# A change to a kernel

A Trainium2 kernel in Tile. Each change is traced through the code before it is run; then its result is given, and at the end why.

## The inputs

From the reference program:

~~~python
D_MODEL = 1024
BATCH = 1
SEQ = 256
DEPTH = 2
GRID_W = 64
HEAD_DIM = 64
POOL_WIDTH = D_MODEL // 4
POOL_WINDOWS = (2, 4, 8, 16)
POOL_GROUP = POOL_WIDTH // len(POOL_WINDOWS)
RWKV_WIDTH = D_MODEL // 4
RWKV_HEADS = RWKV_WIDTH // HEAD_DIM
DECAY_LORA = 32
AAA_LORA = 32
GATE_LORA = 64
GN_EPS = 64e-5
RWKV_IN = 3 * RWKV_WIDTH + 2 * DECAY_LORA + 2 * AAA_LORA + GATE_LORA
ATTN_WIDTH = D_MODEL // 2
ATTN_HEADS = ATTN_WIDTH // HEAD_DIM
ATTN_KV_HEADS = ATTN_HEADS // 4
ATTN_KV_WIDTH = ATTN_KV_HEADS * HEAD_DIM
Q_BLOCK = 128
ROPE_THETA = 10000.0
QK_EPS = 1e-6
IN_WIDTH = POOL_WIDTH + RWKV_IN + ATTN_WIDTH + 2 * ATTN_KV_WIDTH
N_GROUPS = 4
EXPERTS_PER_GROUP = 8
N_EXPERTS = N_GROUPS * EXPERTS_PER_GROUP
TOP_K = 2
EXPERT_HIDDEN = D_MODEL // 2
MOE_BLOCK = 256
DEEPNORM_ALPHA = float((2 * DEPTH) ** 0.25)
DEEPNORM_BETA = float((8 * DEPTH) ** -0.25)
LN_EPS = 1e-5
kernel_name = "hybrid_pool_rwkv7_axialgqa_hiermoe_encoder"
~~~

The reference program's inputs, by name, type and shape:

~~~text
x: float32 [1, 256, 1024]
w_in: float32 [2, 1024, 1984]
mu_prev: float32 [2, 960]
mu_next: float32 [2, 960]
pool_w: float32 [2, 4, 64, 64]
pool_scale: float32 [2, 256]
rw_w0: float32 [2, 2, 256]
rw_w_up: float32 [2, 2, 32, 256]
rw_a0: float32 [2, 2, 256]
rw_a_up: float32 [2, 2, 32, 256]
rw_g_up: float32 [2, 64, 256]
rw_k_k: float32 [2, 256]
rw_k_a: float32 [2, 256]
rw_r_k: float32 [2, 4, 64]
rw_gn_g: float32 [2, 256]
rw_gn_b: float32 [2, 256]
q_norm: float32 [2, 64]
k_norm: float32 [2, 64]
w_o: float32 [2, 1024, 1024]
ln1_g: float32 [2, 1024]
ln1_b: float32 [2, 1024]
router_group: float32 [2, 1024, 4]
router_group_b: float32 [2, 4]
router_expert: float32 [2, 1024, 32]
router_expert_b: float32 [2, 32]
exp_gate: float32 [2, 32, 1024, 512]
exp_up: float32 [2, 32, 1024, 512]
exp_down: float32 [2, 32, 512, 1024]
ln2_g: float32 [2, 1024]
ln2_b: float32 [2, 1024]
~~~

## The kernel

This version passes the check below. Parts that the changes do not touch are left out, as marked.

~~~python
import math
from contextlib import ExitStack
import concourse.bass as bass
import concourse.tile as tile
from concourse import mybir
from concourse._compat import with_exitstack
F32 = mybir.dt.float32
F32R = mybir.dt.float32r
I32 = mybir.dt.int32
U32 = mybir.dt.uint32
AF = mybir.ActivationFunctionType
OP = mybir.AluOpType
AX = mybir.AxisListType
DEPTH = 2
T = 256
D = 1024
HD = 64
NE = 32
CH = 32
NQ = NE // 4
ALPHA = float((2 * DEPTH) ** 0.25)
KAPPA = math.exp(-0.5)
LN_EPS = 1e-5
GN_EPS = 64e-5
QK_EPS = 1e-6
NCP = 36
C_UP = NCP
C_GUP = C_UP + 512
C_PW = C_GUP + 256
C_RT = C_PW + 128
C_BR = C_RT + 320
C_LN = C_BR + 40 + 256
C_TOT = C_LN + 32
K_ID, K_BLK, K_TRI, K_AM = 0, 128, 256, 384
K_LN = K_AM + 256
K_L16 = K_LN + 32
K_I32 = K_L16 + 128
K_BM = K_I32 + 32
K_IOTA = K_BM + 2
K_COS = K_IOTA + 64
K_SIN = K_COS + 128
K_TOT = K_SIN + 128
AHEADS = [3, 3, 3, 3, 4, 2, 2, 3, 3, 3, 3, 3, 3, 2, 1, 0] + [7] * 16
LAG = 10
LOW = [1, 1] + [0] * 14 + [1] * 8 + [0] * 8
RING = 22
RB = 9
START = 9
OVQ = 1
FLIGHT = 22
LN_COLS0 = 704
LN_COLS = 832
VARIANT = [0, 1, 1, 0]
LOX = [1, 1, 0, 1]
PRE = 2
WARM_END = [0, 0, 0, 3, 3, 4, 0, 3]
SETS_SIG = "sigmoid_and_others"
SETS_EXP = "natural_log_exp_and_others"
SETS_SILU = "silu_and_others"
@with_exitstack
def tile_encoder(ctx: ExitStack, tc: tile.TileContext, x_tok, x_t, w_a0, w_a1, w_b0, w_b1, w_o,
                 cols, ln_rows, consts, rcnt, e_w, out):
    nc = tc.nc
    V, A, G, PE = nc.vector, nc.scalar, nc.gpsimd, nc.tensor
    PSUM = bass.MemoryType.PSUM
    cp = ctx.enter_context(tc.tile_pool(name="const", bufs=1))
    wp = ctx.enter_context(tc.tile_pool(name="ring", bufs=RING))
    xp = ctx.enter_context(tc.tile_pool(name="x", bufs=2))
    mp = ctx.enter_context(tc.tile_pool(name="work", bufs=1))
    pp = ctx.enter_context(tc.tile_pool(name="psum", bufs=1, space=PSUM))
    ctx.enter_context(tc.manual_schedule())
    def x8(name):
        return xp.tile([128, 2, D], F32, name=name, tag="x8", bufs=2)
    warm = [iter(())]
    def keep_warm(ps, n=None):
        for _ in range(next(warm[0], 0) if n is None else n):
            PE.matmul(ps.rearrange("p (a t) -> p a t", a=4), lhsT=zero,
                      rhs=zero.rearrange("p (a t) -> p a t", a=1).to_broadcast([128, 4, 128]),
                      start=True, stop=True, skip_group_check=True)
        return ps
    def bank(name):
        return keep_warm(pp.tile([128, 512], F32, name=name, tag="r", bufs=5))
    def bankc(name):
        return keep_warm(pp.tile([128, 512], F32, name=name, tag="c", bufs=3))
    def slab(dt=F32):
        return wp.tile([128, 2048], dt, name="w", tag="w", bufs=RING)
    def slabs2(dt=F32):
        return [slab(dt) for _ in range(2)]
    def ring(src, k=8):
        n = src.shape[-1] // 2
        w = []
        for h in range(2):
            t_ = slab()[:, :n]
            nc.sync.dma_start(out=t_, in_=src[:, n * h:n * h + n])
            w.append(t_.rearrange("p (k n) -> p k n", k=k // 2))
        return lambda i: w[i // (k // 2)][:, i % (k // 2)]
    def mixer_slabs():
        return [slabs2() for _ in range(4)], slabs2(F32R), slabs2(F32R)
    def load_cols(l, E):
        P = E[3][0][:, 0:C_TOT]
        nc.sync.dma_start(out=P, in_=cols[l])
        return P
    E, EX, EB = mixer_slabs()
# ... lines 104 to 109 left out
    wa0 = [t_.rearrange("p (k n) -> p k n", k=4) for t_ in wa0]
    wa0 = (lambda w: lambda i: w[i // 4][:, i % 4])(wa0)
    P = load_cols(0, E)
    wa1 = ring(w_a1[0])
    kc = cp.tile([128, K_TOT], F32, name="kc")
    nc.sync.dma_start(out=kc, in_=consts)
    x = x8("x")
    zero = cp.tile([128, 128], mybir.dt.bfloat16, name="zero")
# ... lines 118 to 130 left out
    eps = cp.tile([128, 6], F32, name="eps")
    for n, v in enumerate((LN_EPS, GN_EPS, QK_EPS, 16.0 * math.log(2.0), -0.5, 1.0)):
        G.memset(eps[:, n:n + 1], v)
    ones = eps[:, 5:6].to_broadcast([128, 128])
    eye64 = cp.tile([128, 64], F32, name="eye64")
    slot = cp.tile([128, 2, NE], F32, name="slot")
    gate = cp.tile([128, 2, NE], F32, name="gate")
    cnt = cp.tile([1, 1], I32, name="cnt")
    cnf = cp.tile([1, 1], F32, name="cnf")
    lnc = cp.tile([128, 392], F32, name="lnc")
# ... lines 141 to 143 left out
    def acc(ps, lhsT, rhs, start=False):
        PE.matmul(ps, lhsT=lhsT, rhs=rhs, start=start, stop=True, skip_group_check=True)
    def mm(ps, lhsT, rhs, start=True, stop=True, pos=None):
        if pos is None:
            PE.matmul(ps, lhsT=lhsT, rhs=rhs, start=start, stop=stop)
        else:
            PE.matmul(ps, lhsT=lhsT, rhs=rhs, start=start, stop=stop, tile_position=pos)
    def rsqrt_act(dst, src, bias, scale=1.0):
        A.activation(dst, src, AF.Ln, bias=bias, scale=scale)
        A.activation(dst, dst, AF.Exp, scale=-0.5)
    def half(h2):
        return slice(64 * h2, 64 * h2 + 64)
    def quad(q4):
        return slice(32 * q4, 32 * q4 + 32)
    def ln_stats(v, i):
        st = tiny([128, 2, 6], "lnst", 2)
        for h in range(2):
            V.bn_stats(st[:, h], v[:, i, 512 * h:512 * h + 512])
        return ln_rstd(st)
    def ln_rstd(st):
        mv = tiny([128, 5], "lnmv", 2)
        V.bn_aggr(mv[:, 0:2], st)
        V.tensor_scalar(mv[:, 2:3], mv[:, 1:2], LN_EPS, None, op0=OP.add)
        G.tensor_tensor(mv[:, 3:4], mv[:, 2:3], eps[:, 4:5], op=OP.pow)
        return mv
    def ln_norm(v, i, mv, on_act=1):
        if on_act:
            V.scalar_tensor_tensor(mv[:, 4:5], mv[:, 0:1], -1.0, mv[:, 3:4], op0=OP.mult, op1=OP.mult)
        for h in range(on_act):
            sl = slice(512 * (1 - h), 512 * (1 - h) + 512)
            A.activation(v[:, i, sl], v[:, i, sl], AF.Identity, scale=mv[:, 3:4], bias=mv[:, 4:5])
        for h in range(2 - on_act):
            o_ = v[:, i, 512 * h:512 * h + 512]
            V.tensor_scalar(o_, o_, mv[:, 0:1], mv[:, 3:4], op0=OP.subtract, op1=OP.mult)
    def s2(shape, name):
        return mp.tile(shape, F32, name=name, tag="r", bufs=RB)
    def s1(shape, name):
        return mp.tile(shape, F32, name=name, tag="s1", bufs=3)
    def tiny(shape, name, bufs=1, dt=F32):
        return mp.tile(shape, dt, name=name, tag=name, bufs=bufs)
    def weight_blocks(EB, wA0, wA1, wo):
        EB = list(EB)
        stream = [w(k) for w in (wA0, wA1) for k in range(8)]
        stream += [wo[h](k) for h in range(2) for k in range(8)]
        ready = []
        def split(m):
            if m == 4:
                EB.extend(slabs2(F32R))
            src, t_, o = stream[m], EB[m % 8 // 2], 1024 * (m % 2)
            n = src.shape[-1]
            hi, lo = t_[:, o:o + n], t_[:, o + 512:o + 512 + n]
            A.copy(hi, src)
            (V, G)[LOW[m]].tensor_tensor(lo, src, hi.bitcast(F32), op=OP.subtract)
            return hi, lo
        def block(m, ahead=None):
            if ahead is None:
                ahead = AHEADS[m]
            while len(ready) < min(m + 1 + ahead, len(stream)):
                ready.append(split(len(ready)))
            return ready[m]
        return block
    def mixer(l, P, x, E, EX, block, wb, resid):
        def cut(t_, off, shape):
            n = math.prod(shape[1:])
            assert off % 2048 + n <= 2048
            v_ = t_[off // 2048][0:shape[0], off % 2048:off % 2048 + n]
            if len(shape) == 2:
                return v_
            ax = "abcd"[:len(shape) - 1]
            return v_.rearrange(f"p ({' '.join(ax)}) -> p {' '.join(ax)}", **{c: d for c, d in zip(ax, shape[1:])})
        E4 = [[None, E[0][1]], E[1]]
        def s4(n):
            return cut(E4[n // 4], 1024 * (n % 4), [128, 1024])
        def xw(k, t0, t1):
            return E[0][0][:, T * k + t0:T * k + t1]
        def c2(shape, n):
            return cut(E[2], 512 * n, shape)
        def col(n, rows=128):
            return P[0:rows, n:n + 1]
        def acc3(ps, l_, r_, first, last=True):
            for n, (a, b) in enumerate(((0, 0), (0, 1), (1, 0))):
                PE.matmul(ps, lhsT=l_[a], rhs=r_[b], start=first and n == 0, stop=last, skip_group_check=True)
        def xs(k, t0, t1):
            return [EX[m][:, T * k + t0:T * k + t1] for m in range(2)]
        def cols_of(b, lo, hi):
            return [v_[:, lo:hi] for v_ in b]
        c0 = tiny([128, 8], "c0")
        kac = tiny([128, 2], "kac")
        def shift(ps, dst, m, rows=128):
            A.activation(dst, ps, AF.Copy, scale=c0[0:rows, m:m + 1])
            V.scalar_tensor_tensor(dst[:, 1:], ps[:, :T - 1], col(m, rows), dst[:, 1:], op0=OP.mult, op1=OP.add)
            V.scalar_tensor_tensor(dst[:, :T - 1], ps[:, 1:], col(8 + m, rows), dst[:, :T - 1],
                                   op0=OP.mult, op1=OP.add)
        def proj_a(m, groups):
            for k in range(8):
                w = block(m + k)
                for ps, off, rows, first in groups:
                    acc3(ps, cols_of(w, off, off + rows), xs(k, 0, T), k == 0 and first)
                yield
        ypl = cut(E[3], 3072, [128, 2, T])
        rv = []
        def side():
            PW = T + 16
            rv.extend([bank("pr"), bankc("pv")])
            for _ in proj_a(8, [(rv[0][:, 0:T], 0, 128, True), (rv[0][:, T:2 * T], 128, 128, False),
                                       (rv[1][:, 0:T], 256, 128, True), (rv[1][:, T:2 * T], 384, 128, False)]):
                yield
            qn_b = P[:, C_BR + 40:C_BR + 40 + 256].rearrange("p (a d) -> p a d", a=4)
            def trig(tab, n, m):
                t_ = tiny([128, 2, 64], "gsq") if m == 3 else cut(E[1], 3696 + 128 * m, [128, 2, 64])
                G.tensor_tensor(t_, tab, qn_b[:, n:n + 1].to_broadcast([128, 2, 64]), op=OP.mult)
                return t_
            gck, gsk, gcq, gsq = trig(cosc, 2, 0), trig(sinc, 3, 1), trig(cosc, 0, 2), trig(sinc, 1, 3)
            rcn = c2([128, 2, T], 0)
            nc.scalar.dma_start(out=rcn, in_=rcnt)
            ps_p, ps_kv = bankc("pp"), bankc("kv")
            for k in range(8):
                w = wb[0](k)
                for j in range(2):
                    acc(ps_p[:, T * j:T * j + T], w[:, 128 * j:128 * j + 128], xw(k, 0, T), k == 0 and j == 0)
                for i in range(2):
                    acc(ps_kv[:, 256 * i:256 * i + 256], xw(k, 128 * i, 128 * i + 128), w[:, 256:512], k == 0 and i == 0)
                if k < 7:
                    yield
# ... lines 268 to 275 left out
            def pooling():
                for j in range(2):
# ... lines 278 to 282 left out
                    if j == 0:
                        G.tensor_tensor(sbb[64:128, 8:8 + T], sa[64:128, 7:7 + T], sa[64:128, 9:9 + T], op=OP.add)
                        G.tensor_copy(sbb[0:64, 8:8 + T], sa[0:64, 8:8 + T])
                    else:
                        G.tensor_tensor(sbb[:, 2:PW - 1], sa[:, 1:PW - 2], sa[:, 3:PW], op=OP.add)
                        G.tensor_tensor(sa[:, 4:PW - 3], sbb[:, 2:PW - 5], sbb[:, 6:PW - 1], op=OP.add)
# ... lines 289 to 295 left out
                    yield
            def rope(ps, nh, gc, gs, i, so, st):
                p4 = ps.rearrange("p (h d) -> p h d", h=nh)
                o, t2 = so.rearrange("p (h d) -> p h d", d=64), st.rearrange("p (h d) -> p h d", d=64)
                V.tensor_tensor(o, p4, gc[:, i:i + 1].to_broadcast([128, nh, 64]), op=OP.mult)
                for hf in range(2):
                    V.tensor_tensor(t2[:, :, 32 * hf:32 * hf + 32], p4[:, :, 32 - 32 * hf:64 - 32 * hf],
                                    gs[:, i:i + 1, 32 * hf:32 * hf + 32].to_broadcast([128, nh, 32]), op=OP.mult)
                G.tensor_tensor(o, o, t2, op=OP.add)
                return o
            def rms(ps, nh, name, sl):
                sq_ = sl.rearrange("p (h d) -> p h d", d=64)
                A.activation(sq_.rearrange("p h d -> p (h d)"), ps, AF.Square)
                ss = tiny([128, nh], name + "s", 2)
                V.tensor_reduce(ss, sq_, axis=AX.X, op=OP.add)
                rsqrt_act(ss, ss, eps[:, 2:3], scale=1.0 / HD)
                return ss
# ... lines 313 to 318 left out
            def q_tr(i):
                pt = bankc("pqt")
                for a in range(4):
                    PE.transpose(pt[:, 128 * a:128 * a + 128], qrs[i][:, 128 * a:128 * a + 128], ident)
                A.copy(qT[:, :, 128 * i:128 * i + 128], pt.rearrange("p (a t) -> p a t", a=4))
            ps_q = [bankc("pq") for _ in range(2)]
            pool_ops = pooling()
            for k in range(8):
# ... lines 327 to 337 left out
                if k > 2:
                    next(pool_ops, None)
                w = wb[1](k)
                for i in range(2):
                    acc(ps_q[i], xw(k, 128 * i, 128 * i + 128), w, k == 0)
                if k == 6:
                    for _ in pool_ops:
                        pass
                    pkt = bankc("pkt")
                    for n in range(2):
                        PE.transpose(pkt[:, 128 * n:128 * n + 128], krs[n].rearrange("p h d -> p (h d)"), ident)
# ... lines 349 to 359 left out
            EY = slabs2(F32R)
            yT.extend([EY[m][:, T * k:T * k + T] for m in range(2)] for k in range(8))
            for j in range(2):
                ps = bankc("pl")
# ... lines 364 to 374 left out
            def lcol(m):
                return P[:, C_LN + 8 * m:C_LN + 8 * m + 8].rearrange("p (k e) -> p k e", e=1).to_broadcast([128, 8, 40])
# ... lines 377 to 397 left out
            def norm(pr_, sm):
                V.reciprocal(sm, sm)
                for u in range(2):
                    V.tensor_scalar(pr_[:, u], pr_[:, u], sm[:, u:u + 1], None, op0=OP.mult)
            def trans(pr_, n):
                pt = bankc("ptp").rearrange("p (u s t) -> p u s t", u=2, s=2)
                for u in range(2):
                    for s in range(2):
                        PE.transpose(pt[:, u, s], pr_[:, u, 128 * s:128 * s + 128], ident)
                pT = c2([128, 2, 2, 128], 3 + n % 3)
                A.copy(pT, pt)
                return pT
            def pv(a, pts):
                po = bankc("po")
                for i in range(2):
                    for s in range(2):
                        for u in range(2):
                            mm(po[half(u), 128 * i:128 * i + 128], Va[:, s, 64 * u:64 * u + 64], pts[i][:, u, s],
                               start=(s == 0), stop=(s == 1))
                A.copy(yT[2 + a][0], po[:, 0:T])
                V.tensor_tensor(yT[2 + a][1], po[:, 0:T], yT[2 + a][0].bitcast(F32), op=OP.subtract)
# ... lines 419 to 447 left out
        def upto(n):
            while sent[0] < n:
                next(gen, None)
                sent[0] += 1
# ... lines 452 to 464 left out
        for k, _ in enumerate(pa0):
# ... lines 466 to 478 left out
        def up(q):
            ps = bank("up").rearrange("p (j t) -> p j t", j=2)
            kd, d = q // 2, q % 2
            for j in range(2):
                o = C_UP + 256 * d + 128 * j
                mm(ps[:, j], P[half(kd), o:o + 128], tw[half(kd)])
            s = s2([128, 2, T], f"sga{q}")
            for j in range(2):
                A.activation(s[:, j], ps[:, j], AF.Sigmoid, bias=col(16 + 2 * q + j))
            sga.append(s)
        def key(j):
            shift(ps2[:, T * j:T * j + T], kf[:, j], 2 + j)
            V.tensor_scalar(kk[:, j], kf[:, j], col(24 + j), None, op0=OP.mult)
        def scan(d):
            L = sga[d].rearrange("p j t -> p (j t)")
            if d == 0:
                V.tensor_tensor_scan(L, smask, L, 0.0, op0=OP.mult, op1=OP.add)
            else:
                V.tensor_tensor_scan(L[:, ::-1], smask, L[:, ::-1], 0.0, op0=OP.mult, op1=OP.add)
# ... lines 498 to 527 left out
        for d in range(2):
            L = sga[d].rearrange("p j t -> p (j t)")
# ... lines 530 to 550 left out
        V.scalar_tensor_tensor(rn, sq, 1.5, rn, op0=OP.add, op1=OP.mult)
# ... lines 552 to 554 left out
        ZR = [s4(2 * d + 1).rearrange("p (a j t) -> p a j t", a=2, j=2) for d in range(2)]
# ... lines 556 to 566 left out
        def q_of(q):
            return q // 4, (q // 2) % 2, q % 2
# ... lines 569 to 590 left out
        def rc(t_):
            return t_[:, 0:256].rearrange("p (r c) -> p c r", c=16)
# ... lines 593 to 595 left out
        def blkv(t_, m, lo_r, lo_c):
            n = 8 // m
            v_ = t_.rearrange("p (n e) -> p n e", n=n)[:, :, 16 * lo_r:16 * (lo_r + m)]
            return v_.rearrange("p n (r c) -> p n r c", c=16)[:, :, :, lo_c:lo_c + m]
        def lane_steps():
            for m in (2, 4, 8):
                n = 8 // m
                X = cut(E[1], 3632, [128, 64])[:, 0:n * m * m].rearrange("p (n i j) -> p n i j", n=n, i=m)
# ... lines 604 to 621 left out
        def chunk_prod(src, d, at):
            ps = [bank("ap").rearrange("p (q t) -> p q t", q=4) for _ in range(2)]
            for q in range(4):
                jh, i = q // 2, q % 2
                for par in range(2):
                    t0 = 128 * i + 64 * par
                    for hh in range(2):
                        mm(ps[hh][half(par), q].rearrange("p (a t) -> p a t", a=2), src[half(hh), jh, t0:t0 + 64],
                           ZR[d][half(hh), :, jh, t0:t0 + 64])
            for hh in range(2):
                V.tensor_tensor(at[:, hh].rearrange("p q a t -> p q (a t)"), ps[hh], mb[d], op=OP.mult)
                next(lanes, None)
        def to_tok(view, name, o=None):
            ps = bank("tk").rearrange("p (i n) -> p i n", i=2)
            for j in range(2):
                for i in range(2):
                    PE.transpose(ps[:, i, 128 * j:128 * j + 128], view(j, i), ident)
            o = s2([128, 2, 256], name) if o is None else o
            A.copy(o, ps)
            return o
# ... lines 642 to 653 left out
        for _ in lanes:
# ... lines 655 to 662 left out
        TA = s2([128, 16, 2, 16], "TA")
        TB = s2([128, 16, 2, 16], "TB")
        V.transpose(TA.rearrange("p q b c -> p c b q"), Tp.rearrange("p c b r -> p c (b r)"))
        V.transpose(TB.rearrange("p q b c -> p c b q"), Tp.rearrange("p c b r -> p r b c"))
        TA = TA.rearrange("p q b c -> p q (b c)")
        TB = TB.rearrange("p q b c -> p q (b c)")
        TNc = [TA[:, 0:8], TB[:, 8:16]]
        TTc = [TB[:, 0:8], TA[:, 8:16]]
        def nat(tile_, q, par):
            hh, jh, i = q_of(q)
            return tile_[half(par), i, 128 * jh + 64 * hh:128 * jh + 64 * hh + 64]
        def bank8(name):
            return bank(name).rearrange("p (q t) -> p q t", q=8)
        def b8(ap, n=64):
            return ap.rearrange("p (q t) -> p q t", q=1).to_broadcast([128, 8, n])
        def bank32(name):
            return bank(name)[:, 0:256].rearrange("p (q t) -> p q t", q=8)
        def each32(ps, lhs, rhs):
            for q in range(8):
                for qd in range(4):
                    mm(ps[quad(qd), q], lhs(q, qd), rhs(q, qd), pos=(32 * qd, 32 * qd))
        def pos_of(q):
            hh, jh, i = q_of(q)
            return 4 * i + 2 * jh + hh
# ... lines 687 to 703 left out
        def key_prod(d):
            at = s4(4 + d).rearrange("p (h q a t) -> p h q a t", h=2, q=4, a=2)
            chunk_prod(Kt[d], d, at)
            ATk[d] = at.rearrange("p h q a t -> p (h q) a t")
# ... lines 708 to 783 left out
        IN, PJ = [], []
# ... lines 785 to 809 left out
        for d in range(2):
            p2 = [bank("js").rearrange("p (j c t) -> p j c t", j=2, t=64) for _ in range(2)]
            js = [[2 * i + par for i in range(2) if 2 * i + par != order[d][3]] for par in range(2)]
            for n in range(2):
                for jh in range(2):
                    for hh in range(2):
                        for m in range(2):
                            for par in range(2):
                                if n < len(js[par]):
                                    c = js[par][n]
                                    q = 4 * hh + 2 * jh + c // 2
                                    acc(p2[par][half(hh), jh, c // 2], nat((Kn, Bn)[m][d], q, par),
                                        W2[d][half(par), q] if m else nat(Vn, q, par), n == jh == m == 0)
            for par in range(2):
                for c in js[par]:
# ... lines 825 to 828 left out
        def chain(s):
            for d in range(2):
                c = order[d][s]
                ps = bank("st").rearrange("p (j t) -> p j t", t=64)
                for jh in range(2):
                    for hh in range(2):
                        mm(ps[half(hh), jh], IN[d][half(hh), jh, c % 2], St[d][c][half(hh), jh])
                sn = late[:, 0, 0, 4 * d + 2 * s - 2:4 * d + 2 * s]
                for jh in range(2):
                    V.scalar_tensor_tensor(sn[:, jh], ps[:, jh], pall[d][:, jh, c:c + 1], PJ[d][:, jh, c],
                                           op0=OP.mult, op1=OP.add)
                St[d][order[d][s + 1]] = sn
        wkv = s2([128, 2, 4, 64], "wkv")
        def local_out(d):
            for jh in range(2):
                for i in range(2):
                    for hh in range(2):
                        q = 4 * hh + 2 * jh + i
                        for m in range(2):
                            for par in range(2):
                                acc(pya[par][half(hh), jh, i], W2[d][half(par), q] if m else nat(Vn, q, par),
                                    (ATb if m else ATk)[d][half(par), q, 1], d == jh == i == m == 0)
        pya = [bank("ya").rearrange("p (j i t) -> p j i t", j=2, t=64) for _ in range(2)]
        chain(1)
# ... lines 853 to 862 left out
        for s in range(1, 4):
            for d in range(2):
                c = order[d][s]
                for jh in range(2):
                    for hh in range(2):
                        acc(p3[half(hh), jh, c], St[d][c][half(hh), jh], HT[d][half(hh), jh, c], s == 1 and d == jh == 0)
        V.tensor_add(wkv, wkv, p3)
        upto(53)
        wk = wkv.rearrange("p j c t -> p (j c t)")
        psm = bank("gm")
        mm(psm, blk, wk)
        cen = s2([128, 512], "cen")
        V.scalar_tensor_tensor(cen, psm, -1.0 / HD, wk, op0=OP.mult, op1=OP.add)
# ... lines 876 to 878 left out
        psv = bank("gv")
        mm(psv, blk, sq2)
        rs = s2([128, 512], "grs")
        rsqrt_act(rs, psv, eps[:, 1:2], scale=1.0 / HD)
        psg = bank("gg").rearrange("p (j t) -> p j t", j=2)
        for j in range(2):
            mm(psg[:, j], P[0:64, C_GUP + 128 * j:C_GUP + 128 * j + 128], sgd)
        V.tensor_mul(cen, cen, rs)
        yrw = s2([128, 2, T], "yrw")
# ... lines 888 to 896 left out
        for k in (6, 7):
            w = block(16 + k)
            for i in range(2):
                acc3(fin[0][i], cols_of(yT[k], 128 * i, 128 * i + 128), w, False)
        def put(i, h, ps):
            o_ = x[:, i, 512 * h:512 * h + 512]
            V.scalar_tensor_tensor(o_, o_, ALPHA, ps, op0=OP.mult, op1=OP.add)
        def second(i):
            ps = bankc("wo")
            for k in range(8):
                acc3(ps, cols_of(yT[k], 128 * i, 128 * i + 128), block(24 + k), k == 0)
                yield
            put(i, 1, ps)
        return [lambda i=i: put(i, 0, fin[0][i]) for i in range(2)], [second(i) for i in range(2)]
    def ln_load(l, n, one=False):
        gb = []
        t_ = slab() if one else None
        for m in range(4):
            b = t_[:, 512 * m:512 * m + 512] if one else s2([128, 512], "lnr")
            nc.sync.dma_start(out=b, in_=ln_rows[l, n + m // 2:n + m // 2 + 1, 512 * (m % 2):512 * (m % 2) + 512].to_broadcast([128, 512]))
            gb.append(b)
        return gb
    def loads(l):
        for q in range(NQ):
            for n in range(24):
                t_ = slab()
                nc.sync.dma_start(out=t_, in_=e_w[l, q, n])
                yield t_.rearrange("p (a n) -> p a n", a=4)
    def route_all(l, xh, wo_tail):
        gb = ln_load(l, 0)
        mask = tiny([128, 2, NE], "mask")
        iota32 = iota[:, 0:32]
        x1T = x8("x1T")
        xk = [xh[:, i].rearrange("p (c k) -> p k c", k=8) for i in range(2)]
        def route(i):
            xt = x1T[:, i].rearrange("p (k t) -> p k t", k=8)
            for kp in range(2):
                ps = (bankc if i else bank)("xtp")
                keep_warm(ps, 5 * i * (1 - kp))
                ps = ps.rearrange("p (k t) -> p k t", k=4)
# ... lines 937 to 941 left out
            for k in range(8):
                mm(ps, xt[:, k], lnc["rt"][:, k], start=(k == 0), stop=(k == 7))
            yield
            lg = tiny([128, 40], "lg", bufs=2)
            V.tensor_add(lg, ps, lnc["br"])
            yield
            g8 = tiny([128, 8], "g8", bufs=2)
            V.max(g8, lg[:, 0:8])
            yield
            gi = tiny([128, 8], "gi", 2, U32)
            V.max_index(gi, g8, lg[:, 0:8])
            yield
            gf = tiny([128, 8], "gf", bufs=2)
            V.tensor_scalar(gf[:, 0:1], gi[:, 0:1], 1.0, None, op0=OP.add)
            yield
            pen = tiny([128, 4], "pen", bufs=2)
            V.tensor_scalar(pen, iota[:, 0:4], gf[:, 0:1], -1e30, op0=OP.not_equal, op1=OP.mult)
            yield
            el = tiny([128, 32], "el", bufs=2)
            V.tensor_tensor(el.rearrange("p (g e) -> p g e", g=4), lg[:, 8:40].rearrange("p (g e) -> p g e", g=4),
                            pen.rearrange("p (g e) -> p g e", e=1).to_broadcast([128, 4, 8]), op=OP.add)
            yield
            e8 = tiny([128, 8], "e8", bufs=2)
            V.max(e8, el)
            yield
            ei = tiny([128, 8], "ei", 2, U32)
            V.max_index(ei, e8, el)
            yield
            ef = tiny([128, 2], "ef", bufs=2)
            V.tensor_scalar(ef, ei[:, 0:2], 1.0, None, op0=OP.add)
            yield
            oh = tiny([128, 2, NE], "oh", bufs=2)
            for n in range(2):
                V.tensor_scalar(oh[:, n], iota32, ef[:, n:n + 1], None, op0=OP.is_equal)
            ohs.append(oh)
            ps = keep_warm(bank("rk"), 3)[:, 0:32]
            if i:
                for n in range(2):
                    mm(ps, ones, ohs[0][:, n], start=(n == 0), stop=False)
            for n in range(2):
                mm(ps, tri, oh[:, n], start=(i == n == 0), stop=(n == 1))
            yield
            V.tensor_add(mask[:, i], oh[:, 0], oh[:, 1])
            V.scalar_tensor_tensor(slot[:, i], ps, 1.0, mask[:, i], op0=OP.add, op1=OP.mult)
            yield
            V.tensor_scalar(gf[:, 1:2], g8[:, 0:1], -1.0, None, op0=OP.mult)
            V.tensor_tensor(gf[:, 3:4], e8[:, 1:2], e8[:, 0:1], op=OP.subtract)
            ex = tiny([128, 4], "ex", bufs=2)
            A.activation(ex, lg[:, 0:4], AF.Exp, bias=gf[:, 1:2], accum_out=gf[:, 2:3])
            A.activation(gf[:, 4:5], gf[:, 3:4], AF.Exp)
# ... lines 992 to 999 left out
        NST = 13
        st = [tiny([128, 2, 6], "lnst", 2) for _ in range(2)]
        first, second = wo_tail
        def stats(i, h):
            V.bn_stats(st[i][:, h], xh[:, i, 512 * h:512 * h + 512])
        for _ in range(2):
            next(second[0])
        for i in range(2):
            first[i]()
            stats(i, 0)
        for _ in second[0]:
            pass
        stats(0, 1)
        mv0 = ln_rstd(st[0])
        ln_norm(xh, 0, mv0)
        for _ in range(6):
            next(second[1])
        next(r0)
        for _ in second[1]:
            pass
        stats(1, 1)
        next(r0)
        mv1 = ln_rstd(st[1])
        ln_norm(xh, 1, mv1)
        next(r1)
        oh0 = s1([128, 2, 4, CH], "OH")
        banks = gather_banks()
        x1k = xh.rearrange("p i (c k) -> p i k c", k=8)
        for n in range(2, NST + LAG):
            if n < NST:
                next(r0)
            if n == 3:
                next(r1)
            if n - LAG >= 2:
                next(r1)
            if n == NST - 1:
                one_hot_half(oh0, 0)
                gather_half(banks, x1k, oh0, 0)
        one_hot_half(oh0, 1)
        xr = x8("xr")
        def exps():
            next(r0)
            next(r1)
        def gates():
            for r in (r0, r1):
                for _ in r:
                    pass
            yield
            for i in range(2):
                for h in range(2):
                    sl = (slice(None), i, slice(512 * h, 512 * h + 512))
                    V.tensor_tensor(xr[sl], xh[sl], gb[h], op=OP.mult)
                    V.tensor_tensor(xr[sl], xr[sl], gb[2 + h], op=OP.add)
                A.mul(xr[:, i], xr[:, i], ALPHA)
        def count():
            cm = tiny([128, 1], "cm")
            V.tensor_reduce(cm, slot.rearrange("p i e -> p (i e)"), axis=AX.X, op=OP.max)
            pcm = bank("pcm")
            PE.transpose(pcm[0:1, 0:128], cm, ident)
            V.tensor_reduce(cnf, pcm[0:1, 0:128], axis=AX.X, op=OP.max)
            V.tensor_copy(cnt, cnf)
        return xr, (oh0, banks), exps, gates, count
    def gather_half(ps, x1k, oh, i):
        for k in range(8):
            acc(ps[k // 4][:, k % 4], x1k[:, i, k], oh[:, i].rearrange("p a s -> p (a s)"), i == 0 and k % 4 == 0)
    def gather_banks():
        return [bank("xg").rearrange("p (k s) -> p k s", k=4) for _ in range(2)]
    def one_hot(slots):
        oh = s1([128, 2, 4, CH], "OH")
        io = iota[:, 0:CH].rearrange("p (a b s) -> p a b s", a=1, b=1).to_broadcast([128, 2, 4, CH])
        V.tensor_tensor(oh, io, slots.rearrange("p i (a s) -> p i a s", s=1).to_broadcast([128, 2, 4, CH]), op=OP.is_equal)
        return oh
    def one_hot_half(oh, i):
        io = iota[:, 0:CH].rearrange("p (a s) -> p a s", a=1).to_broadcast([128, 4, CH])
        V.tensor_tensor(oh[:, i], io, slot[:, i, 0:4].rearrange("p (a s) -> p a s", s=1).to_broadcast([128, 4, CH]),
                        op=OP.is_equal)
    def experts(l, x1, xr, oh0, exps, gates, count, wts, feed):
        x1k = x1.rearrange("p i (c k) -> p i k c", k=8)
        def gather_steps(oh):
            banks = gather_banks()
            for i in range(2):
                for k in range(8):
                    acc(banks[k // 4][:, k % 4], x1k[:, i, k], oh[:, i].rearrange("p a s -> p (a s)"), i == 0 and k % 4 == 0)
                    yield banks
        def gathered(banks, split_ev=False):
            xg = []
            for h in range(2):
                ps = banks[h]
                t_ = s2([128, 4, 128], "xg")
                for k in range(4):
                    m = 4 * h + k
                    if split_ev and h:
                        V.tensor_scalar(t_[:, k], ps[:, k], lnc["g1"][:, m:m + 1], lnc["b1"][:, m:m + 1], op0=OP.mult, op1=OP.add)
                    else:
                        A.activation(t_[:, k], ps[:, k], AF.Identity, scale=lnc["g1"][:, m:m + 1], bias=lnc["b1"][:, m:m + 1])
                xg.append(t_)
            return xg
        def gather(oh):
            banks = None
            for banks in gather_steps(oh):
                pass
            return gathered(banks)
        def gated(oh, gts):
            V.tensor_tensor(oh, oh, gts.rearrange("p i (a s) -> p i a s", s=1).to_broadcast([128, 2, 4, CH]), op=OP.mult)
        def slots_t(oh):
            pt = bank("oht")
            for i in range(2):
                PE.transpose(pt[:, 128 * i:128 * i + 128], oh[:, i].rearrange("p a s -> p (a s)"), ident)
            oht = s1([128, T], "OHT")
            A.copy(oht, pt[:, 0:T])
            return oht
        def gate_up(xg, w, between=lambda n: None):
            ps_g, ps_u = bankc("pg"), bankc("pu")
            for m, ps in enumerate((ps_g, ps_u)):
                for k in range(8):
                    wk_ = w(8 * m + k)
                    for a in range(4):
                        mm(ps[quad(a)], xg[k // 4][:, k % 4, CH * a:CH * a + CH], wk_(a), start=(k == 0), stop=(k == 7))
                    between(8 * m + k)
            h_ = s2([128, 512], "h")
            A.activation(h_, ps_g, AF.Silu)
            V.tensor_mul(h_, h_, ps_u)
            return h_
        def hid_t(h_):
            h3 = h_.rearrange("p (c k) -> p k c", k=4)
            pt = bank("pht")
            for k in range(4):
                PE.transpose(pt[:, 128 * k:128 * k + 128], h3[:, k], ident)
            hT = s2([128, 4, 128], "hT")
            V.tensor_copy(hT, pt.rearrange("p (k s) -> p k s", k=4))
            return hT
        def down(hT, w, between=lambda n: None):
            y = []
            for hf in range(2):
                py = bank("py")
                for k in range(4):
                    wk_ = w(16 + 4 * hf + k)
                    for a in range(4):
                        mm(py[quad(a)], hT[:, k, CH * a:CH * a + CH], wk_(a), start=(k == 0), stop=(k == 3))
                    between(4 * hf + k)
                y_ = s2([128, 512], "y")
                A.copy(y_, py)
                y.append(y_)
            return y
        def combine(oht, y, hf, i):
            ps = bank("pc")
            mm(ps, oht[:, 128 * i:128 * i + 128], y[hf])
            o_ = xr[:, i, 512 * hf:512 * hf + 512]
            V.tensor_add(o_, o_, ps)
        def combine_all(oht, y):
            for hf in range(2):
                for i in range(2):
                    combine(oht, y, hf, i)
        def four(t_, q):
            return t_[:, :, 4 * q:4 * q + 4]
        def overflow():
            cv = nc.values_load(cnt[0:1, 0:1], min_val=0, max_val=T)
            with tc.If(cv > CH):
                ovf = s2([128, 3, 2, NE], "ovf")
                sl, gt, tmp = (ovf[:, m] for m in range(3))
                V.tensor_copy(sl, slot)
                V.tensor_copy(gt, gate)
                with tc.For_i(0, T // CH - 1, 1):
                    V.tensor_scalar(sl, sl, float(CH), None, op0=OP.subtract)
                    with tc.For_i(0, NQ, 1) as qi:
                        def wt(n):
                            def piece(a):
                                t_ = s2([128, 512], "ow")
                                v_ = e_w[l, :, n][bass.ds(qi, 1)].rearrange("o p n -> (o p) n")
                                nc.scalar.dma_start(out=t_, in_=v_[:, 512 * a:512 * a + 512])
                                return t_
                            return piece
                        oh = one_hot(sl[:, :, 0:4])
                        xg = gather(oh)
                        gated(oh, gt[:, :, 0:4])
                        oht = slots_t(oh)
                        combine_all(oht, down(hid_t(gate_up(xg, wt)), wt))
                        for z in (sl, gt):
                            V.tensor_copy(tmp[:, :, 0:NE - 4], z[:, :, 4:NE])
                            V.tensor_copy(tmp[:, :, NE - 4:NE], z[:, :, 0:4])
                            V.tensor_copy(z, tmp)
        def late_half(h):
            ps, t_ = oh0[1][h], s2([128, 4, 128], "xg")
            for k in range(4):
                acc(ps[:, k], x1k[:, 1, 4 * h + k], oh0[0][:, 1].rearrange("p a s -> p (a s)"))
            for k in range(4):
                m = 4 * h + k
                if k % 2:
                    V.tensor_scalar(t_[:, k], ps[:, k], lnc["g1"][:, m:m + 1], lnc["b1"][:, m:m + 1], op0=OP.mult, op1=OP.add)
                else:
                    A.activation(t_[:, k], ps[:, k], AF.Identity, scale=lnc["g1"][:, m:m + 1], bias=lnc["b1"][:, m:m + 1])
            xg.append(t_)
        xg = []
        late_half(0)
        oh, done = oh0[0], None
        for q in range(NQ):
            def w(n):
                t_ = wts.pop(0)
                wts.extend(v_ for v_ in (next(feed, None),) if v_ is not None)
                return lambda a: t_[:, a]
            more = q + 1 < NQ
            cut_ = q == OVQ
            if q:
                gated(oh, four(gate, q))
            nxt, oht, steps = [None], [], None
            def step(n):
                for _ in range(n):
                    nxt[0] = next(steps, nxt[0])
            def between(n):
                nonlocal steps
                if q == 0 and n == 1:
                    late_half(1)
                    exps()
                    A.preload_act_table_set(SETS_SILU)
                    more_ = gates()
                    next(more_)
                    gated(oh, four(gate, q))
                    next(more_, None)
                if done is not None and n < 4:
                    combine(*done, n // 2, n % 2)
                elif n == (4 if q else 7):
                    oht.append(slots_t(oh))
                elif n == 6 and more and not cut_:
                    ohn.append(one_hot(four(slot, q + 1)))
                    steps = gather_steps(ohn[0])
                elif n > 7 and steps is not None:
                    step(1)
            ohn = []
            h_ = gate_up(xg, w, between)
            if steps is not None:
                step(8)
            hT = hid_t(h_)
            if q == 0:
                count()
            if steps is not None:
                xg = gathered(nxt[0])
                oh = ohn[0]
            done = oht[0], down(hT, w)
            if cut_:
                combine_all(*done)
                done = None
                overflow()
                oh = one_hot(four(slot, q + 1))
                xg = gather(oh)
            if q == NQ - 2:
                gb = ln_load(l, 2, l + 1 < DEPTH)
        last = l + 1 == DEPTH
        block = None
        warm[0] = iter(WARM_END)
        if not last:
            slabs = mixer_slabs()
            nP = load_cols(l + 1, slabs[0])
            ws = [ring(src[l + 1]) for src in (w_a0, w_a1, w_b0, w_b1)] + [[ring(w_o[l + 1, h]) for h in range(2)]]
            block = weight_blocks(slabs[2], *ws[:2], ws[4]), ws[2:4]
        pcs = []
        for i in range(2):
            for hf in range(2):
                ps = bank("pc")
                mm(ps, done[0][:, 128 * i:128 * i + 128], done[1][hf])
                pcs.append(ps)
        if not last:
            A.preload_act_table_set(SETS_SIG)
            if PRE:
                block[0](0, PRE - 1)
        def add(i, hf):
            o_ = xr[:, i, 512 * hf:512 * hf + 512]
            V.tensor_add(o_, o_, pcs[2 * i + hf])
        add(0, 0)
        add(0, 1)
        mv0 = ln_stats(xr, 0)
        add(1, 0)
        if last:
            def scaled(i, mv, n):
                for e, lo, hi in ((V, 0, n), (G, n, 1024)):
                    if e is G:
                        o_ = xr[:, i, lo:hi]
                        G.tensor_scalar(o_, o_, mv[:, 0:1], mv[:, 3:4], op0=OP.subtract, op1=OP.mult)
                        G.tensor_tensor(o_, o_, gb[1][:, lo - 512:hi - 512], op=OP.mult)
                        G.tensor_tensor(o_, o_, gb[3][:, lo - 512:hi - 512], op=OP.add)
                    else:
                        for m, (c, op0, op1) in enumerate(((0, OP.subtract, OP.mult), (3, OP.mult, OP.add))):
                            for h in range(2):
                                o_ = xr[:, i, 512 * h:min(hi, 512 * h + 512)]
                                V.scalar_tensor_tensor(o_, o_, mv[:, c:c + 1], gb[2 * m + h][:, 0:min(hi - 512 * h, 512)],
                                                       op0=op0, op1=op1)
                    (nc.sync if e is V else nc.scalar).dma_start(out=out[:, i, lo:hi], in_=xr[:, i, lo:hi])
            scaled(0, mv0, LN_COLS0)
            add(1, 1)
            scaled(1, ln_stats(xr, 1), LN_COLS)
            return None, None, None, None, None
        ln_norm(xr, 0, mv0)
        add(1, 1)
        mv1 = ln_stats(xr, 1)
        ln_norm(xr, 1, mv1, 0)
        E, EX, EB = slabs
        xf = E[0][0].rearrange("p (k t) -> p k t", k=8)
        xh, xl = [EX[m].rearrange("p (k t) -> p k t", k=8) for m in range(2)]
        for i in range(2):
            xnk = xr[:, i].rearrange("p (c k) -> p k c", k=8)
            sl = [(slice(None), slice(4 * kp, 4 * kp + 4), slice(128 * i, 128 * i + 128)) for kp in range(2)]
            for kp in range(2):
                ps = (bankc if i else bank)("xtp").rearrange("p (k t) -> p k t", k=4)
                for k in range(4):
                    PE.transpose(ps[:, k], xnk[:, 4 * kp + k], ident)
                for k in range(4):
                    z = 4 * kp + k
                    o_ = (slice(None), z, slice(128 * i, 128 * i + 128))
                    g_, b_ = lnc["g2"][:, z:z + 1], lnc["b2"][:, z:z + 1]
                    if VARIANT[2 * i + kp]:
                        A.activation(xf[o_], ps[:, k], AF.Identity, scale=g_, bias=b_)
                    else:
                        V.tensor_scalar(xf[o_], ps[:, k], g_, b_, op0=OP.mult, op1=OP.add)
            for kp in range(2):
                if VARIANT[2 * i + kp]:
                    A.copy(xh[sl[kp]], xf[sl[kp]])
                else:
                    V.tensor_copy(xh[sl[kp]], xf[sl[kp]])
                (V, G)[LOX[2 * i + kp]].tensor_tensor(xl[sl[kp]], xf[sl[kp]], xh[sl[kp]].bitcast(F32), op=OP.subtract)
        def resid():
            for i in range(2):
                for hf in range(2):
                    o_ = xr[:, i, 512 * hf:512 * hf + 512]
                    G.tensor_tensor(o_, o_, gb[hf], op=OP.mult)
                    yield
                    G.tensor_tensor(o_, o_, gb[2 + hf], op=OP.add)
                    yield
        return xr, slabs, nP, block, resid()
    wb = [ring(w_b0[0]), ring(w_b1[0])]
    nc.sync.dma_start(out=x, in_=x_tok)
    wo = [ring(w_o[0, h]) for h in range(2)]
    block = weight_blocks(EB, wa0, wa1, wo), wb
    slabs = E, EX, EB
    resid = iter(())
    for l in range(DEPTH):
        wo_tail = mixer(l, P, x, *slabs[:2], *block, resid)
        feed = loads(l)
        wts = [next(feed) for _ in range(FLIGHT)]
        xr, oh0, exps, gates, count = route_all(l, x, wo_tail)
        x, slabs, P, block, resid = experts(l, x, xr, oh0, exps, gates, count, wts, feed)
def _consts():
    import numpy as np
# ... lines 1341 to 1348 left out
    for d in range(2):
        gt = (t[None] > s[:, None]) if d == 0 else (t[None] < s[:, None])
        ge = (t[None] >= s[:, None]) if d == 0 else (t[None] <= s[:, None])
        k[:, K_AM + 128 * d:K_AM + 128 * d + 64] = gt
        k[:, K_AM + 128 * d + 64:K_AM + 128 * d + 128] = ge
        same = (s[:, None] // 32) == (t[None] // 32)
# ... lines 1355 to 1372 left out
    rc = np.zeros((256, T), f)
    for g, w in enumerate((2, 4, 8, 16)):
        lo, hi = np.clip(tok - w // 2, 0, T), np.clip(tok + w - w // 2, 0, T)
        rc[64 * g:64 * g + 64] = f(1.0) / (hi - lo).astype(f)
    return k, np.ascontiguousarray(rc.reshape(2, 128, T).transpose(1, 0, 2))
def _layout(inp):
# ... lines 1379 to 1381 left out
    L = DEPTH
# ... lines 1383 to 1388 left out
    at = 256 + 960
# ... lines 1390 to 1392 left out
    def win(c):
        return np.ascontiguousarray(g["w_in"][:, :, c].reshape(L, 128, 8 * len(c)))
# ... lines 1395 to 1406 left out
    mt = [wdad - rw, gd - rw, (k - rw)[:128], (k - rw)[128:], (r - rw)[:128], (r - rw)[128:], (v - rw)[:128], (v - rw)[128:]]
    for m, ix in enumerate(mt):
        c[:, :len(ix), m] = g["mu_prev"][:, ix]
        c[:, :len(ix), 8 + m] = g["mu_next"][:, ix]
    def two(o, a):
        c[:, :, o:o + 2] = a.reshape(L, 2, 128).transpose(0, 2, 1)
# ... lines 1413 to 1430 left out
    c[:, :, C_BR:C_BR + 296] = br[:, None]
    for m, name in enumerate(("ln1_g", "ln1_b", "ln2_g", "ln2_b")):
        c[:, :, C_LN + 8 * m:C_LN + 8 * m + 8] = g[name].reshape(L, 128, 8)
    d["cols"] = c
    d["ln_rows"] = np.ascontiguousarray(np.stack([g["ln1_g"], g["ln1_b"], g["ln2_g"], g["ln2_b"]], 1))
    d["consts"], d["rcnt"] = _consts()
    gu = [g[n].reshape(L, NQ, 4, 128, 8, 512).transpose(0, 1, 4, 3, 2, 5) for n in ("exp_gate", "exp_up")]
    dn = g["exp_down"].reshape(L, NQ, 4, 128, 4, 2, 512).transpose(0, 1, 5, 4, 3, 2, 6).reshape(L, NQ, 8, 128, 4, 512)
    d["e_w"] = np.ascontiguousarray(np.concatenate(gu + [dn], 2)).reshape(L, NQ, 24, 128, 2048)
    return d
def kernel(**inputs):
# ... lines 1442 to 1446 left out
    for name, a in _layout(inputs).items():
        arrays[f"in_{name}_dram"] = a
        args.append(nc.dram_tensor(f"in_{name}_dram", a.shape, F32, kind="ExternalInput").ap())
    o = nc.dram_tensor("out_0_dram", (1, T, D), F32, kind="ExternalOutput").ap()
# ... lines 1451 to 1456 left out
~~~

## The check

Each version is built for the chip and then run in the instruction-level simulator with its race detector on. The run must end, and the outputs must be finite and agree with the reference within bounds. A version can fail by a data race, a semaphore race, a deadlock, NaN or inf, wrong values, a read of memory that it has not written, or a refusal by the build. The simulator fills memory that was never written with NaN and refuses most reads of bytes that still belong to an earlier tile. Tile gives a tile its slot at its first write; tiles of one tag take their slots in the order in which the code first writes them, while other ready work may be reordered; a deadlock over slots is found when the kernel is built.

## Change 1, to the kernel above

~~~diff
--- before.py
+++ after.py
@@ -46,7 +46,6 @@
 RING = 22
 RB = 9
 START = 9
-OVQ = 1
 FLIGHT = 22
 LN_COLS0 = 704
 LN_COLS = 832
@@ -1109,13 +1108,16 @@
             A.copy(oht, pt[:, 0:T])
             return oht
         def gate_up(xg, w, between=lambda n: None):
-            ps_g, ps_u = bankc("pg"), bankc("pu")
-            for m, ps in enumerate((ps_g, ps_u)):
+            out_ = []
+            for m in range(2):
+                ps = bankc(("pg", "pu")[m])
+                out_.append(ps)
                 for k in range(8):
                     wk_ = w(8 * m + k)
                     for a in range(4):
                         mm(ps[quad(a)], xg[k // 4][:, k % 4, CH * a:CH * a + CH], wk_(a), start=(k == 0), stop=(k == 7))
                     between(8 * m + k)
+            ps_g, ps_u = out_
             h_ = s2([128, 512], "h")
             A.activation(h_, ps_g, AF.Silu)
             V.tensor_mul(h_, h_, ps_u)
@@ -1189,16 +1191,19 @@
                 else:
                     A.activation(t_[:, k], ps[:, k], AF.Identity, scale=lnc["g1"][:, m:m + 1], bias=lnc["b1"][:, m:m + 1])
             xg.append(t_)
+        def load():
+            wts.extend(v_ for v_ in (next(feed, None),) if v_ is not None)
         xg = []
         late_half(0)
+        count()
         oh, done = oh0[0], None
         for q in range(NQ):
             def w(n):
                 t_ = wts.pop(0)
-                wts.extend(v_ for v_ in (next(feed, None),) if v_ is not None)
+                if q or n > 3:
+                    load()
                 return lambda a: t_[:, a]
             more = q + 1 < NQ
-            cut_ = q == OVQ
             if q:
                 gated(oh, four(gate, q))
             nxt, oht, steps = [None], [], None
@@ -1215,12 +1220,18 @@
                     next(more_)
                     gated(oh, four(gate, q))
                     next(more_, None)
+                if q == 0 and n == 3:
+                    overflow()
+                    ohn.append(one_hot(four(slot, q + 1)))
+                    for _ in range(4):
+                        load()
                 if done is not None and n < 4:
                     combine(*done, n // 2, n % 2)
                 elif n == (4 if q else 7):
                     oht.append(slots_t(oh))
-                elif n == 6 and more and not cut_:
-                    ohn.append(one_hot(four(slot, q + 1)))
+                elif n == 6 and more:
+                    if q:
+                        ohn.append(one_hot(four(slot, q + 1)))
                     steps = gather_steps(ohn[0])
                 elif n > 7 and steps is not None:
                     step(1)
@@ -1229,18 +1240,10 @@
             if steps is not None:
                 step(8)
             hT = hid_t(h_)
-            if q == 0:
-                count()
             if steps is not None:
                 xg = gathered(nxt[0])
                 oh = ohn[0]
             done = oht[0], down(hT, w)
-            if cut_:
-                combine_all(*done)
-                done = None
-                overflow()
-                oh = one_hot(four(slot, q + 1))
-                xg = gather(oh)
             if q == NQ - 2:
                 gb = ln_load(l, 2, l + 1 < DEPTH)
         last = l + 1 == DEPTH
~~~

### Trace

1. The diff, hunk by hunk.
 - `OVQ` goes; its only printed use, `cut_ = q == OVQ`, goes too.
 - `gate_up` makes "pg" and "pu" one at a time. PSUM tag "c", 3 banks.
 - `count()` moves from after the first `hid_t` to before the q loop. It touches tag "r" bank "pcm", `cm`, `cnf`, `cnt` and reads `slot`.
 - `w` skips the refill for q = 0, n = 0..3. Tag "w", 22 slabs.
 - `between(3)` at q = 0 gains `overflow()`, the `one_hot` for q = 1, and four loads.
 - At n = 6 the one-hot is made only for q > 0, and q = 1 now takes the interleaved path.
 - The `cut_` block goes: `combine_all`, `overflow`, `one_hot`, `gather`.

2. The lazy "pu". In the outer q = 0 pass, "pg" is written at n = 0..3, then the conditional body runs its own `gate_up`. Does tag "c" hold? Live there: outer pg, inner pg, inner pu, which is 3 of 3. `hid_t`, `down`, `slots_t`, `gather_banks` and `combine` use `bank`, tag "r". Inner pg and pu end at `A.activation(h_, ps_g, AF.Silu)` and `V.tensor_mul(h_, h_, ps_u)`, so the next loop trip finds two free banks. Outer pu is first written at n = 8, after the block, with two free. Earlier "c" tiles ("xtp", "wo") were evacuated in routing. Full, but it fits.

3. The open accumulation. Outer pg has `start=(k == 0)` at n = 0 and `stop` at k = 7; the block runs between k = 3 and k = 4. Could an inner `start` clear its bits? The PSUM page of the Trainium skill confines the clearing to the bank written and the quadrants touched. Inner matmuls write other banks, since the outer pg still has readers and holds its own. The bits are hardware state, not touched by a branch. The sum continues correctly. Whether the builder objects to a group open over a branch is not stated by the Trainium skill; no printed line suggests such a check.

4. `count()` before the loop: is `slot` complete? `one_hot_half(oh0, 1)` in `route_all` reads `slot[:, 1, 0:4]`, and `one_hot_half(oh0, 0)` reads row 0; each row is written whole by `V.scalar_tensor_tensor(slot[:, i], ...)`. Both precede the call, so all 32 columns are there. Banks: oh0's two "xg" banks plus "pcm" is 3 of 5. The transpose input and `ident` are F32 in SBUF; the reduce reads one PSUM operand on VectorE. `cnt` is written by `V.tensor_copy(cnt, cnf)` well before `nc.values_load(cnt...)` at n = 3. For l = 1, the previous load of `cnt` is a tracked reader.

5. What `overflow()` reads at n = 3. `gate`: at n = 1 `next(more_)` drains r0 and r1 to their ends, and the following `gated(oh, four(gate, q))` reads it; later q use other columns with no further routing step, so every column is written by then. `xr`: the second `next(more_, None)` at n = 1 runs the multiplies, adds and `A.mul(xr[:, i], xr[:, i], ALPHA)`. So the additions by `combine` in the block come after the scale. Had the call stood at n = 0, the base would have overwritten them; n = 3 is after n = 1. `x1k` is normalised x, unaltered by experts. `lnc` is already used by `late_half`. No missing producer.

6. Arithmetic. The block adds the rows with slot above 32; the ordinary passes add slots 1..32. `sl` and `gt` are copies, so `slot` and `gate` stay whole for q = 1..7. Addition into `xr` in a different order changes only rounding. The rotation restores the columns after eight inner trips, then the outer trip subtracts another 32. Unchanged.

7. SBUF tag "r", RB = 9, at n = 3. Outer xg halves: 2 (half 1 was appended at n = 1, and k = 4..7 still read it). The four "lnr" tiles of `gb` ended in `gates`. Inside: ovf 1, inner xg 2, leaving 4 for "ow" and h. In `down`: 2 + 1 + hT + y0 + y1 = 6, leaving 3 for "ow". Does an allocation that cycles strictly run into the long-lived xg? In the old form ovf already lived through 96 "ow" tiles in the same tag, so slots come from those that are free, as the text about the free pool says. Each "ow" is consumed by one matmul at once. No cycle.

8. Tag "s1", 3 slots. oh0 is live until `slots_t` at q = 0, n = 7. Inside: "OH" and "OHT", total 3 of 3. `gated(oh, ...)` works in place. At the next trip, "OH" was read last by `slots_t` and "OHT" by `combine_all`, both within the trip. After the block ohn takes a slot: oh0, ohn, then the n = 7 "OHT" makes 3. In q = 1, gated oh and the first OHT live; OHT is last read at n = 3 by `combine`, before the n = 4 `slots_t`. At n = 6 the new one-hot can take the first OHT's slot, which is freed. Sufficient.

9. PSUM tag "r", 5 banks, inside the block: gather takes 2, freed by `gathered`; then "oht", "pht", "py", "py", "pc", each evacuated promptly. The oh0 banks were read by `late_half(0)` before the q loop and by `late_half(1)` at n = 1. Nothing outer remains, so five are available.

10. Refills. Old: 22 in flight, one pop and one load per n. New: pops at n = 0..3 bring `wts` to 18, and after the block four loads bring it to 22; from n = 4 pop and load pair up, `if q or n > 3`. Numbers in `down` are 16..23, above 3. Order in the list stays FIFO, so w(4) pops the fifth tile. Slabs 0..3 are free after their matmuls, which precede the loads in code, so the four DMA writes find slots. Total drawn from `feed` is 192 as before, so the later `slab()` in `ln_load` and `mixer_slabs` sees the same ring.

11. Names. `ohn = []` is bound before `gate_up` is called, so `between` finds it. `steps` is nonlocal and set at n = 6 for q = 0 from `ohn[0]`; the branch order at q = 0 has n = 7 go to `slots_t`, n = 6 to `steps`. Steps at n = 8..15 plus `step(8)` give 16, all matmuls. For q = 1, n = 6 appends its own. `overflow`'s `gate_up` uses the default `between`, so no recursion; its `xg` and `oh` are local. For q = 1, `done` is now combined at q = 2, n < 4, and q = 7's by the tail "pc" banks. No expert is dropped or doubled.

12. Waits. Removing the `cut_` block removes no explicit semaphore; dependencies are drawn from accesses. ACT table: `A.preload_act_table_set(SETS_SILU)` at n = 1 precedes the block, which uses Silu, Identity and Copy, the kinds already used under that set after the old call point. At n = 3 PE waits on DMAs, not on later V work, so values_load, which needs only `cnt`, is met.

13. Weighing. The unseen parts of route and route_all are not relied on beyond what printed readers imply. The riskiest access is the block's writes while outer pg is half summed and "c" and "s1" are exactly full; `V.tensor_mul(h_, h_, ps_u)` frees "c" each trip, and `combine_all` frees "s1". The second risk, `xr` additions before its base, is closed by `next(more_, None)` at n = 1. Residual doubt lies in the builder's handling of a branch amid an open group. The forecast is a pass.

Verdict before the run: it passes the check (chance of passing: 77 in 100).

### Result

The version deadlocked.

~~~text
DeadlockException: Deadlock detected!
Tile ovf_2109 (needed by I-2108, BassTileConditionalBlock from kernel.py::1159) is waiting for a slot of tag 'r' of pool 'work' (bufs=9); only 2 of that tag's slots are held (by xg_2021, xg_2045), but this control-flow block can't start until as many are free as its body uses.
If the tiles on a line above must be live at the same time, raise bufs= for their tag or give some of them another tag.
  line 1455, in kernel: with tile.TileContext(nc) as tc:
~~~

## Trying a fix

The message says that the conditional block may start only when as many slots of SBUF tag 'r' are free as its body uses; `xg_2021` and `xg_2045` hold 2 of 9. They are the outer gathered halves, which k = 4..7 still read after `overflow()`. The body's `ovf`, two "xg", "h", "hT" and two "y" make 7 tiles, and 96 "ow" pieces of `s2([128, 512], "ow")` push its use above 7. Step 7 counted momentary lifetimes, not the block's entry demand. Moving `overflow()` to `between(3)` set it off: formerly no outer "xg" was live there. A repair must take "ow" out of tag 'r' without more SBUF. The change already leaves four slabs of tag "w" unfilled at n = 0..3, so four reused slabs can carry the pieces.

~~~diff
--- before.py
+++ after.py
@@ -1165,7 +1165,8 @@
                     V.tensor_scalar(sl, sl, float(CH), None, op0=OP.subtract)
                     with tc.For_i(0, NQ, 1) as qi:
+                        ow = [slab() for _ in range(4)]
                         def wt(n):
                             def piece(a):
-                                t_ = s2([128, 512], "ow")
+                                t_ = ow[n % 4][:, 512 * a:512 * a + 512]
                                 v_ = e_w[l, :, n][bass.ds(qi, 1)].rearrange("o p n -> (o p) n")
                                 nc.scalar.dma_start(out=t_, in_=v_[:, 512 * a:512 * a + 512])
~~~

The body now uses 7 slots of tag 'r', and 9 less the two outer halves leaves 7. In tag "w" 18 weight slabs stay held and the body takes the other 4, which the loads after the block refill. Tags "c" and "s1" hold one outer tile each beside two inner ones, within 3. Reuse of a slab is ordered by tracked accesses. All these counts are exact, so an unseen holder would deadlock again; the open sum across the branch is also untried. Chance of passing: 82 in 100.

The patched version passed the check.

The run confirms that the block starts once "ow" leaves tag "r", that four slabs suffice, and that the build accepts an open sum across the branch; it was not run on a chip. The body runs only when `cv > CH`. The printed lines do not show whether the inputs of the check reach that, so the pass alone does not prove the values that the body computes. "which k = 4..7 still read" fits half 1; half 0 is read again by "pu". The patch cures the build deadlock and keeps the change's early `overflow()`. Taking "ow" out of the tag is not the only repair, as "A repair must" has it: calling `overflow()` where no outer tile of SBUF tag "r" is live, neither an `xg` nor the `y` tiles of `done`, would also free the slots.

## Why change 1 failed

Tile schedules a conditional block as one unit, and inside the kernel's `tc.manual_schedule()` the block keeps its place, so a slot held by a tile whose last reader comes after the block cannot become free for it. Before the change, `combine_all(*done)` stood in front of `overflow()` and `not cut_` kept the next `xg` from being gathered ahead, so no tile of that tag had a reader behind the call.

On a chip. The build stops while the instructions are being ordered, so no program exists and nothing reaches a chip.

The trace in hindsight. Step 7 went wrong. It reached the right tag and the right two tiles, "Outer xg halves: 2", then counted peak liveness ("leaving 3 for "ow"") and closed with "No cycle". It assumed it to be enough that slots inside the block are handed out one by one as `ow` tiles die. The question to ask was what the block needs free at its start, and who frees what is held. The exact reservation rule stands only in the message.

Its "the old form" comparison looked at how long `ovf` lived inside the block and passed over what was live outside it at the call. Step 13 ranked "c" and "s1" as riskiest and left out "r". Its doubt about a branch amid an open group did not come true: the patched version keeps that branch and passes.

To carry over. When a Tile conditional block is moved into the middle of other work, list for each tag the tiles written before it and still read after it that its body does not use, and compare the slots left with what the whole body uses, up to all the slots of the tag, not with its peak of live tiles. Here two held tiles of a nine-slot tag were enough to stop the block.
